# A change to a kernel

A Trainium2 kernel in raw Bass. Each change is traced through the code before it is run; then its result is given, and at the end why.

## The inputs

From the reference program:

~~~python
D_MODEL = 1024
BATCH = 1
SEQ = 512
DEPTH = 1
HEAD_DIM = 64
NSA_HEADS = 8
NSA_KV_GROUPS = 2
NSA_HPG = NSA_HEADS // NSA_KV_GROUPS
CMP_BLOCK = 32
CMP_STRIDE = 16
CMP_HIDDEN = 256
SEL_BLOCK = 64
SEL_TOPK = 16
NSA_WINDOW = 512
Q_BLOCK = 128
FORCE_SCORE = 1e6
DIL_GROUPS = ((128, 1), (512, 4), (2048, 16))
DIL_HPG = 4
DIL_HEADS = DIL_HPG * len(DIL_GROUPS)
DIL_BLOCK = 128
D_FF = -(-8 * D_MODEL // (3 * 256)) * 256
NSA_Q = NSA_HEADS * HEAD_DIM
NSA_KV = 3 * 2 * NSA_KV_GROUPS * HEAD_DIM
NSA_GATE = NSA_HEADS * 3
DIL_QKV = 3 * DIL_HEADS * HEAD_DIM
MERGE_GATE = 2 * D_MODEL
IN_SPLITS = tuple(int(c) for c in np.cumsum([NSA_Q, NSA_KV, NSA_GATE, DIL_QKV]))
D_IN = NSA_Q + NSA_KV + NSA_GATE + DIL_QKV + MERGE_GATE
NSA_OUT = NSA_HEADS * HEAD_DIM
DIL_OUT = DIL_HPG * HEAD_DIM
N_ALIBI = NSA_HEADS + DIL_HEADS
EPS = 1e-6
NEG_INF = -1e30
TINY = 1e-30
kernel_name = "hybrid_nsa_dilated_alibi_trunk"
_drawn_inputs = setup_inputs
def setup_inputs(seed: int = 0) -> dict:
    key = jax.random.key(seed)
    ks = jax.random.split(key, 16)
    def nrm(k, shape, fan):
        return jax.random.normal(k, shape, jnp.float32) * (fan ** -0.5)
    def gain(k, shape):
        return 1.0 + 0.01 * jax.random.normal(k, shape, jnp.float32)
    return {
        "x": jax.random.normal(ks[0], (BATCH, SEQ, D_MODEL), jnp.float32),
        "norm_mix": gain(ks[1], (DEPTH, D_MODEL)),
        "w_in": nrm(ks[2], (DEPTH, D_MODEL, D_IN), D_MODEL),
        "pe_k": 0.1 * jax.random.normal(ks[3], (DEPTH, CMP_BLOCK, HEAD_DIM), jnp.float32),
        "pe_v": 0.1 * jax.random.normal(ks[4], (DEPTH, CMP_BLOCK, HEAD_DIM), jnp.float32),
        "w_ck1": nrm(ks[5], (DEPTH, CMP_BLOCK * HEAD_DIM, CMP_HIDDEN), CMP_BLOCK * HEAD_DIM),
        "w_ck2": nrm(ks[6], (DEPTH, CMP_HIDDEN, HEAD_DIM), CMP_HIDDEN),
        "w_cv1": nrm(ks[7], (DEPTH, CMP_BLOCK * HEAD_DIM, CMP_HIDDEN), CMP_BLOCK * HEAD_DIM),
        "w_cv2": nrm(ks[8], (DEPTH, CMP_HIDDEN, HEAD_DIM), CMP_HIDDEN),
        "w_up_nsa": nrm(ks[9], (DEPTH, NSA_OUT, D_MODEL), NSA_OUT),
        "w_up_dil": nrm(ks[10], (DEPTH, DIL_OUT, D_MODEL), DIL_OUT),
        "w_out": nrm(ks[11], (DEPTH, D_MODEL, D_MODEL), D_MODEL),
        "norm_ffn": gain(ks[12], (DEPTH, D_MODEL)),
        "w_ffn_in": nrm(ks[13], (DEPTH, D_MODEL, 2 * D_FF), D_MODEL),
        "w_ffn_out": nrm(ks[14], (DEPTH, D_FF, D_MODEL), D_FF),
        "norm_final": gain(ks[15], (D_MODEL,)),
    }
def setup_inputs(seed=0):
    import zlib
    import numpy as np
    out = dict(_drawn_inputs(seed))
    spreads = {}
    factors = {'norm_mix': 8.0, 'pe_k': 8.0, 'pe_v': 10.514, 'norm_ffn': 33.077, 'norm_final': 32.717}
    for name, (base, spread) in spreads.items():
        noise = np.random.default_rng([zlib.crc32(name.encode()), seed]).standard_normal(out[name].shape)
        drawn = base * np.exp(spread * noise) if base else spread * noise
        out[name] = __import__('jax').numpy.asarray(drawn.astype(out[name].dtype))
    for name, factor in factors.items():
        out[name] = (out[name] * factor).astype(out[name].dtype)
    return out
~~~

## The kernel

This version passes the check below. Parts that the changes do not touch are left out, as marked.

~~~python
from contextlib import ExitStack
import concourse.bass as bass
from concourse import mybir
F32 = mybir.dt.float32
F32R = mybir.dt.float32r
I32 = mybir.dt.int32
ALU = mybir.AluOpType
ACT = mybir.ActivationFunctionType
AX = mybir.AxisListType
P = 128
D = 1024
S = 512
KC = D // P
TT = S // P
HD = 64
NH = 8
# ... lines 17 to 19 left out
FT = FF // P
SEVEN = tuple(range(5, 21))
# ... lines 22 to 27 left out
QSCALE = HD ** -0.5
# ... lines 29 to 34 left out
U_CMP, U_QB, U_KB, U_VB, U_QA, U_KA, U_VA, U_GM, U_UP, U_WO, U_IN, U_OUT = 0, 1, 4, 7, 10, 12, 13, 14, 22, 26, 30, 52
N_UNITS = U_OUT + FT // 2
SLOT = KC * VA_N
# ... lines 38 to 49 left out
def sevens(u):
    return sum(v < u for v in SEVEN)
def plains(u):
    return u - sevens(u)
def schedule():
# ... lines 55 to 90 left out
    halves = []
# ... lines 92 to 101 left out
    halves = [(n, 4 * h) for n in tile for h in range(2)]
# ... lines 103 to 133 left out
TILE_BANK = {}
# ... lines 135 to 157 left out
def trunk(nc, x, norm_mix, w_in, pe_k, pe_v, w_ck1, w_ck2, w_cv1, w_cv2, w_up_nsa, w_up_dil,
          w_out, norm_ffn, w_ffn_in, w_ffn_out, norm_final, out, scratch):
    with ExitStack() as ctx:
        def sem(name):
            return ctx.enter_context(nc.semaphore(name))
        def at(name, shape, offset, dt=F32):
            return nc.alloc_sbuf_tensor_at(name, [P, *shape], dt, offset=offset)
        A = BASE
        E = A + 32768
        Fo = E + 26624
        B = Fo + 10240
        C = B + 6 * 4 * SLOT
        Dd = C + 16384
        G = Dd + 36864
        H = G + 4 * 4400
# ... lines 173 to 199 left out
        ident = at("ident", [P], G)
        dist = at("dist", [S], G + 512, I32)
        cmask = at("cmask", [S], G + 2560)
        mask0 = at("mask0", [256], G + 4608)
        mask2 = at("mask2", [P], G + 5632)
        distc = at("distc", [TT, CMP], G + 6144, I32)
        maskc = at("maskc", [TT, CMP], G + 6656)
        pct = [at(f"pc_t{g}", [S], G + 7168 + 2048 * g) for g in range(2)]
        hs = at("hs", [2, 2, 2 * CMP], G + 11264)
        hrows = at("h_rows", [CH], H + 5120)
        kc = at("kc", [2 * CMP], G + 12288)
        vc = at("vc", [2, HD], G + 4608)
        vcst = at("vc_stack", [4, 2, HD], G + 5120)
        w2k = at("w2k", [2, 2, HD], G + 13056)
        w2v = at("w2v", [2, HD], G + 14080)
        crows = at("crows", [P], G + 14592)
        cst = at("cst", [2, 32], G + 15104)
        cvec = at("cvec", [48], G + 15360)
        gate = at("gate", [TT, NH * 3], G + 15552)
        st = at("st", [4, 8], G + 15936)
        ust = at("ust", [2, 4, TT], G + 16064)
        dm = at("dm", [NG, TT, 4], G + 16192)
        tok = at("tok", [TT, 2, 4], G + 16416)
        dmx = at("dmx", [3, TT, 2], G + 16544)
        de = at("de", [NG, TT, 2], G + 16640)
        dz = at("dz", [NG, TT, 2], G + 16736)
        dw = at("dw", [NG, TT, 2], G + 16832)
        dwl = at("dwl", [2, TT, 2], G + 16928)
        rrow = at("rrow", [S], H + 12288)
        ones = at("ones", [P], G + 17024)
# ... lines 230 to 239 left out
        actt = at("act_t", [FT, S], A)
        ahi, alo = (at(f"a_{k}", [2, 2, S], A + 45056 + o, F32R) for k, o in (("hi", 0), ("lo", 8192)))
        tg = at("tanh_g", [2, S], A + 61440)
        tm = at("gate_mul", [2, S], A + 65536)
        gfin = at("gfin", [D], G + 512)
        ss_end = at("ss_end", [2], G + 16416)
        sq = at("square", [D], H)
        gs = at("gate_scaled", [2, S], H + 4096)
        xg = at("xg", [TT, D], Dd)
        ahi7 = [[at(f"wa_hi{j}", [KC, P], o, F32R), at(f"wa22_hi{j}", [4, P], o2, F32R)]
                for j, o, o2 in ((0, Dd + 32768, G + 4608), (1, H, G + 8704))]
        alo7 = [[at(f"wa_lo{j}", [KC, P], o, F32R), at(f"wa22_lo{j}", [4, P], o2, F32R)]
                for j, o, o2 in ((0, H + 8192, G + 6656), (1, H + 14464, G + 10752))]
        shi7, slo7 = ([r[j][:, 0:2048].rearrange("p (b k n) -> p b k n", b=4, k=4) for j in range(2)] for r in (whi, wlo))
        s7 = [at(f"weight_sums{j}", [4, 4, P], B + 4 * SLOT * (4 + j)) for j in range(2)]
# ... lines 255 to 264 stand in the diff
        x_in = [sem(f"x_in{q}") for q in range(4)]
        first_raw = [sem(f"first_raw{q}") for q in range(4)]
        second_hi, second_lo, ss_dve = sem("second_hi"), sem("second_lo"), sem("ss_dve")
        pe_rows_in = sem("pe_rows_in")
        rows_in, w2_in, gfin_in, x2_in = sem("rows_in"), sem("w2_in"), sem("gfin_in"), sem("x2_in")
        wck_in = [sem("wck_k_in"), sem("wck_v_in")]
        raw_full = [sem("raw_full0"), sem("raw_full1")]
        hi_done, lo_done, w_used = sem("hi_done"), sem("lo_done"), sem("w_used")
        pool_step, consts_ready = sem("pool_step"), sem("consts_ready")
        dve_step = sem("dve_step")
        rows_turned, cvec_ready = sem("rows_turned"), sem("cvec_ready")
        pe_rows_turned, codes_ready, ss_added = sem("pe_rows_turned"), sem("codes_ready"), sem("ss_added")
        ss_ready, n_turned, n_hi, n_lo = (sem(k) for k in ("ss_ready", "n_turned", "n_hi", "n_lo"))
        first_hi, first_lo = (sem(k) for k in ("first_hi", "first_lo"))
        r_ready, r_spread, rrow_ready, ones_ready = (
            sem(k) for k in ("r_ready", "r_spread", "rrow_ready", "ones_ready"))
        cmp_tile_evac, rhalf_ready = sem("cmp_tile_evac"), sem("rhalf_ready")
        tile_ready, tile_evac_act, tile_evac_dve = (sem(k) for k in ("tile_ready", "tile_evac_act", "tile_evac_dve"))
        gm_tanh = sem("gm_tanh")
        cmp_tile_ready, blk_zeroed, blk_same, blk_cross, h_ready, h_tanh, h_rows_ready, h_spun, hs_ready = (
            sem(k) for k in ("cmp_tile_ready", "blk_zeroed", "blk_same", "blk_cross", "h_ready",
                              "h_tanh", "h_rows_ready", "h_spun", "hs_ready"))
        kv_ready, kv_evac = sem("kv_ready"), sem("kv_evac")
        v_rows_out = [sem("v_rows1_out"), sem("v_rows2_out")]
        v_rows_in = [sem("v_rows1_in"), sem("v_rows2_in")]
        ds_ready, ds_max, ds_exp, dstat_out, dstat_in, de_sub, de_exp, dw_ready, dw_out, dw_in = (
            sem(k) for k in ("ds_ready", "ds_max", "ds_exp", "dstat_out", "dstat_in", "de_sub", "de_exp",
                             "dw_ready", "dw_out", "dw_in"))
        dp_ready, dt_ready, dt_evac, do_ready, do_evac = (
            sem(k) for k in ("dp_ready", "dt_ready", "dt_evac", "do_ready", "do_evac"))
        cs_ready, cs_added, cs_sub, cs_exp, cp_ready, ct_ready, pct_ready = (
            sem(k) for k in ("cs_ready", "cs_added", "cs_sub", "cs_exp", "cp_ready", "ct_ready", "pct_ready"))
        cbias_ready, vc_zeroed, vc_ready = (sem(k) for k in ("cbias_ready", "vc_zeroed", "vc_ready"))
        gate_tanh, gate_ready = sem("gate_tanh"), sem("gate_ready")
        s_ready, s_max, s_exp, p_ready, t_ready, t_evac, o_ready, y_evac = (
            sem(k) for k in ("s_ready", "s_max", "s_exp", "p_ready", "t_ready", "t_evac", "o_ready", "y_evac"))
        k_hi, k_lo, q_hi, q_lo = (sem(k) for k in ("k_hi", "k_lo", "q_hi", "q_lo"))
# ... lines 302 to 309 stand in the diff
        gu_ready, g_scaled, gu_tanh, gt_mul, gu_free = (
            sem(k) for k in ("gu_ready", "g_scaled", "gu_tanh", "gt_mul", "gu_free"))
        a_hi, a_lo, fo_ready, x3_sum, x3_ss, fin_ready, out_done = (
            sem(k) for k in ("a_hi", "a_lo", "fo_ready", "x3_sum", "x3_ss", "fin_ready", "out_done"))
        xg_ready, x3_early, r3_ready, last_ready, eps_ready, part_ready, root_ready = (
            sem(k) for k in ("xg_ready", "x3_early", "r3_ready", "last_ready", "eps_ready", "part_ready", "root_ready"))
        def slot_view(ring, u, k, n):
            return ring[u % 2][:, 0:k * n].rearrange("p (k n) -> p k n", k=k)
        def unit_used(u):
            if u == U_CMP:
# ... lines 320 to 324 left out
            if u < U_IN - 1:
                return w_used, u - U_WO + 1
            return wo_ready, 2 * TT
        def last_parts():
            whole = [(t, slice(512 * half, 512 * half + 512), ps[2 * t + half][:]) for t in range(TT) for half in range(2)]
            return whole[:7] + [(3, slice(512 + 256 * q, 768 + 256 * q), ps[q][:, 0:256]) for q in range(2)]
        def rows_of(g):
            return slice(HD * g, HD * g + HD)
# ... lines 333 to 339 left out
        def blk_part(eng, a, g, s):
            rows = slice(HD * s, HD * s + HD)
            src = ctmp[HD * g:HD * g + HD, a, :].rearrange("p (s q c) -> p s q c", s=2, q=8)[:, s]
            code = cvec[rows, 16 + PP * a:32 + PP * a].rearrange("p (b q) -> p b q", q=8)
            for b in range(2):
                ins = eng.tensor_tensor(
                    blk[a][rows, 8 * b:8 * b + 8, g, 0:31], src[:, :, b:b + 31],
                    code[:, b, :].unsqueeze(2).to_broadcast([HD, 8, 31]), ALU.add)
            return ins
        def multiplied(u):
            return (m_done, 7 * sevens(u) + 7) if u in SEVEN else (gu_ready, plains(u) + 2)
        block = ctx.enter_context(nc.Block())
        @block.sync
        def _(sp_):
            w_in_v = w_in[0].rearrange("(k p) n -> p k n", p=P)
            def load(u):
                if u >= 2:
                    sp_.wait_ge(lo_done, u - 1)
# ... lines 358 to 374 left out
                elif u < U_WO:
                    cols = slice(256 * (u - U_UP), 256 * (u - U_UP) + 256)
# ... lines 377 to 382 left out
                else:
                    dst = slot_view(raw, u, 2, D)
                    for k in range(2):
                        r = 256 * (u - U_WO) + P * k if u < U_IN else 256 * (u - U_OUT) + P * k
                        w = w_out if u < U_IN else w_ffn_out
# ... lines 388 to 443 left out
            def load_in(s, j, count):
                sp_.wait_ge(lo_done, count)
# ... lines 446 to 457 left out
            def load_out(i, s):
                sp_.wait_ge(lo_done, i * 2 + (U_OUT + s - 1))
# ... lines 460 to 467 left out
            sp_.wait_ge(m_done, 7 * len(SEVEN))
# ... lines 469 to 480 left out
        def _(pool):
# ... lines 482 to 514 left out
            for r in range(4):
                rows = slice(CMP * r, CMP * r + CMP)
                pool.tensor_copy(vcst[rows, r, :, :], vc[rows, :, :]).then_inc(vc_ready, 1)
            for f in range(KC):
                pool.wait_ge(m_hi, f + 1)
                pool.tensor_tensor(mlo[:, f, :], mt[:, f % 2, 2, :], mhi[:, f, :].bitcast(F32),
                                   ALU.subtract).then_inc(m_lo, 1)
            pool.wait_ge(h_lo, 2 * TT)
            pool.wait_ge(lo_done, U_IN + 3)
            h_f, l_f = hhi[:].bitcast(F32), hlo[:].bitcast(F32)
            first, second = slice(0, 4), slice(4, 8)
            early, late = slice(0, 256), slice(256, 512)
            link(pool.tensor_tensor(t7[:, 2], h_f[:, second, late], h_f[:, first, late], ALU.subtract))
            link(pool.tensor_tensor(t7[:, 2], t7[:, 2], l_f[:, second, late], ALU.add))
            pool.tensor_tensor(t7[:, 2], t7[:, 2], l_f[:, first, late], ALU.subtract).then_inc(t_made, 1)
            pool.wait_ge(t_made, 1)
            link(pool.tensor_tensor(t7[:, 1], t7[:, 2], h_f[:, first, early], ALU.add))
            pool.tensor_tensor(t7[:, 1], t7[:, 1], l_f[:, first, early], ALU.add).then_inc(t_made, 1)
            pool.wait_ge(t_made, 2)
            link(pool.tensor_tensor(t7[:, 3], h_f[:, second, early], t7[:, 1], ALU.subtract))
            pool.tensor_tensor(t7[:, 3], t7[:, 3], l_f[:, second, early], ALU.add).then_inc(t_made, 1)
            for u in SEVEN:
                k, s = sevens(u), u % 2
                w = slot_view(raw, s, KC, 256)
                pool.wait_ge(raw_full[s], raw_count(U_IN + u))
                if u - 2 in SEVEN:
# ... lines 541 to 554 stand in the diff
            def split_hi(u):
                act.wait_ge(raw_full[u % 2], raw_count(u))
                if u >= 2:
                    act.wait_ge(*unit_used(u - 2))
                n = unit_parts(u)[1]
                act.copy(whi[u % 2][:, 0:n], raw[u % 2][:, 0:n]).then_inc(hi_done, 1)
            for row, src in ((0, norm_mix[0]), (8, norm_ffn[0])):
                act.dma_start(crows[row:row + 8, :], src.rearrange("(a b) -> a b", b=P)).then_inc(rows_in, 16)
            for row, src in ((32, pe_k), (48, pe_v)):
                act.dma_start(crows[row:row + PP, :],
                              src[0].rearrange("(a two) d -> a (two d)", two=2)).then_inc(pe_rows_in, 16)
            def first_split_hi(q):
                part = slice(512 * q, 512 * q + 512)
                act.wait_ge(first_raw[q], 16)
                act.copy(whi[0][:, part], raw[0][:, part]).then_inc(hi_done if q == 3 else first_hi, 1)
            def second_split_hi(h):
                part = slice(1024 * h, 1024 * h + 1024)
                act.wait_ge(raw_full[1], raw_count(U_CMP + 1))
                act.copy(whi[1][:, part], raw[1][:, part]).then_inc(hi_done if h else second_hi, 1)
# ... lines 574 to 580 left out
            def turned_hi(k):
                act.wait_ge(n_turned, k + 1)
                act.activation(nhi[:, k, :], ps[k % 4][:], ACT.Copy, scale=cvec[:, k:k + 1]).then_inc(n_hi, 1)
# ... lines 584 to 603 left out
            def tile(n):
# ... lines 605 to 612 left out
                elif by_act(n):
# ... lines 614 to 616 left out
                    if u == U_VA:
                        act.activation(gate[:, a, :], b[:, 256:VA_N], ACT.Tanh, scale=rhalf[:, 0, a:a + 1]).then_inc(gate_tanh, 1)
# ... lines 619 to 621 left out
                    act.activation(dst, b[:, 0:256], ACT.Copy, scale=st[:, 3, a:a + 1]).then_inc(tile_evac_act, 1)
            def gate_of_merge(n):
                act.wait_ge(tile_evac_dve, evac_count(n))
                f = 2 * (TILES[n][0] - U_GM) + TILES[n][1]
                act.activation(gm[:, f, :], gm[:, f, :], ACT.Tanh, scale=0.5).then_inc(gm_tanh, 1)
            def cmp_hidden():
                act.wait_ge(h_ready, 1)
                act.activation(th[:], ps[2][:, 0:CH], ACT.Tanh, scale=0.5).then_inc(h_tanh, 1)
            def cmp_spin():
                act.wait_ge(h_spun, 1)
                act.copy(hs[:].rearrange("p m kv c -> p (m kv c)"), ps[3][:, 0:CH]).then_inc(hs_ready, 1)
            def k_parts_hi():
                act.wait_ge(tile_evac_dve, evac_count(LAST_TILE[U_KA]))
                act.wait_ge(dt_ready, 16)
                act.copy(khl[:, 0], ka[:]).then_inc(k_hi, 1)
            def q_parts_hi(j):
# ... lines 638 to 641 left out
                act.copy(qhl[j % 2][:, 0], qa[:, j]).then_inc(q_hi, 1)
# ... lines 643 to 652 left out
            def y_split_hi(part):
                if part == 0:
                    act.wait_ge(do_evac, 4)
                    act.wait_ge(t_ready, 2 * NSA_N)
                    act.copy(yhi[:, 4:6, :], yb[:]).then_inc(y_hi, 1)
                    act.wait_ge(y_evac, 3)
                    act.copy(yhi[:, 0:3, :], ya[:, 0:3, :]).then_inc(y_hi, 1)
                else:
                    act.wait_ge(y_evac, 4)
                    act.copy(yhi[:, 3, :], ya[:, 3, :]).then_inc(y_hi, 1)
            for job, n in SCHEDULE:
# ... lines 664 to 669 left out
                elif job == "dil_scores":
                    g, tiles = DIL_STEPS[n % 4]
                    for hh in range(2):
                        act.wait_ge(ds_max, 2 * n + hh + 1)
                        for i in tiles:
                            a, b = dil_cuts(g)[i]
                            ins = act.activation(dp[:, hh, a:b], dp[:, hh, a:b], ACT.Exp, scale=-1.0,
# ... lines 677 to 681 left out
                elif job == "dil_turn":
# ... lines 683 to 686 left out
                    for hh in range(2):
                        if hh:
                            act.wait_ge(dt_ready, 2 * n + 2)
                        act.copy(pt[:, n % 2, hh, 0:w], ps[2 + hh][:, 0:w]).then_inc(dt_evac, 1)
# ... lines 691 to 693 left out
                elif job == "cmp_turn":
                    for g in range(2):
                        act.wait_ge(ct_ready, g + 1)
                        act.copy(pct[g][:], ps[g][:]).then_inc(pct_ready, 1)
# ... lines 698 to 707 left out
                elif job == "turn":
# ... lines 709 to 712 left out
                    for r in range(2):
                        act.wait_ge(t_ready, 2 * n + r + 1)
                        act.copy(npt[:, n % 2, r, :], ps[4 + r][:]).then_inc(t_evac, 1)
# ... lines 716 to 719 left out
            for f in range(KC):
# ... lines 721 to 723 left out
                act.copy(mhi[:, f, :], mt[:, f % 2, 2, :]).then_inc(m_hi, 1)
            for u in range(U_WO + 1, U_IN + 1):
# ... lines 726 to 731 left out
            for t in range(TT):
                for half in range(2):
                    act.wait_ge(h_turned, 2 * t + half + 1)
                    for k in range(4 * half, 4 * half + 4):
                        ins = act.activation(hhi[:, k, P * t:P * t + P], ps[2 * t + half][:, P * (k % 4):P * (k % 4) + P],
                                             ACT.Copy, scale=cvec[:, 8 + k:9 + k])
# ... lines 738 to 740 left out
            def unit_hi(u):
                s = u % 2
                act.wait_ge(raw_full[s], raw_count(U_IN + u))
                if u >= 2:
                    act.wait_ge(*multiplied(u - 2))
                else:
                    act.wait_ge(gu_ready, 1)
                act.copy(whi[s][:, 0:2048], raw[s][:, 0:2048]).then_inc(hi_done, 1)
            def plain_hi(u):
                s = u % 2
                act.wait_ge(raw_full[s], raw_count(U_IN + u))
                same = [v for v in SEVEN if v < u and v % 2 == s]
                if same:
                    act.wait_ge(m_done, 7 * sevens(same[-1]) + 3)
# ... lines 755 to 775 stand in the diff
                else:
                    act.wait_ge(t1_made, 3)
                act.copy(thi[:, b], t7[:, b]).then_inc(t_hi, 1)
            unit_hi(1)
            square_x2(2)
            square_x2(3)
            unit_hi(2)
            tanh_gate(0)
            tanh_gate(1)
            unit_hi(3)
            act.wait_ge(x2_out, 16)
            part_of_t(0, 2)
            part_of_t(1, 1)
            tanh_gate(2)
            unit_hi(4)
# ... lines 791 to 804 stand in the diff
            tanh_gate(FT - 1)
            act.wait_ge(gu_free, 24)
            with act.Fori(0, FT // 4) as i:
                for s in range(2):
                    o = 1 - s
                    act.wait_ge(w_used, i * 2 + (s + 3))
                    act.copy(ahi[:, o, :, :], actt[:, bass.ds(i * 4 + (2 * s + 2), 2), :]).then_inc(a_hi, 1)
                    act.wait_ge(raw_full[o], i * 32 + raw_count(U_OUT + 1 + s))
                    act.copy(whi[o][:, 0:2048], raw[o][:, 0:2048]).then_inc(hi_done, 1)
            def square(n):
# ... lines 815 to 820 left out
            def root(t):
# ... lines 822 to 824 left out
                act.activation(st[:, 1, t:t + 1], total, ACT.Sqrt, scale=1.0 / D,
                               bias=st[:, 0, 4 + t:5 + t]).then_inc(root_ready, 1)
            def final_scale(t):
                act.wait_ge(xg_ready, t + 1)
                act.wait_ge(r3_ready, t + 1)
                act.activation(xg[:, t, :], xg[:, t, :], ACT.Copy, scale=st[:, 3, t:t + 1]).then_inc(fin_ready, 1)
# ... lines 831 to 845 left out
            act.activation(xg[:, 3, 0:512], xg[:, 3, 0:512], ACT.Copy, scale=st[:, 3, 3:4]).then_inc(fin_ready, 1)
# ... lines 847 to 849 left out
        def _(dve):
# ... lines 851 to 855 left out
            def split_lo(u):
                dve.wait_ge(hi_done, u + 1)
                n = unit_parts(u)[1]
                dve.tensor_tensor(wlo[u % 2][:, 0:n], raw[u % 2][:, 0:n], whi[u % 2][:, 0:n].bitcast(F32),
                                  ALU.subtract).then_inc(lo_done, 1)
# ... lines 861 to 873 left out
            def spread_r(norm, bank):
                dve.wait_ge(r_spread, norm + 1)
                dve.tensor_copy(rrow[:], ps[bank][:]).then_inc(rrow_ready, 1)
# ... lines 877 to 881 left out
            def first_split_lo(q):
                part = slice(512 * q, 512 * q + 512)
                if q == 3:
                    dve.wait_ge(hi_done, 1)
                else:
                    dve.wait_ge(first_hi, q + 1)
                dve.tensor_tensor(wlo[0][:, part], raw[0][:, part], whi[0][:, part].bitcast(F32),
                                  ALU.subtract).then_inc(lo_done if q == 3 else first_lo, 1)
            def second_split_lo(h):
                part = slice(1024 * h, 1024 * h + 1024)
                if h:
                    dve.wait_ge(hi_done, U_CMP + 2)
# ... lines 894 to 896 left out
                ins.then_inc(lo_done if h else second_lo, 1)
            def turned_x_lo(k):
                dve.wait_ge(n_hi, k + 1)
                dve.scalar_tensor_tensor(out=nlo[:, k, :], in0=ps[k % 4][:], scalar=cvec[:, k:k + 1],
                                         in1=nhi[:, k, :].bitcast(F32), op0=ALU.mult, op1=ALU.subtract).then_inc(n_lo, 1)
# ... lines 902 to 967 left out
            def gate_of_merge(n):
                dve.wait_ge(tile_ready, n - 1)
                dve.scalar_tensor_tensor(out=gm[:, 2 * (TILES[n][0] - U_GM) + TILES[n][1], :], in0=ps[TILE_BANK[n]][:],
                                         scalar=1.0, in1=rrow[:], op0=ALU.mult, op1=ALU.mult).then_inc(tile_evac_dve, 1)
            def tile(n):
# ... lines 973 to 982 left out
                elif u == U_VA:
                    dve.wait_ge(gate_tanh, a + 1)
                    dve.tensor_scalar(gate[:, a, :], gate[:, a, :], 0.5, 0.5, ALU.mult, ALU.add).then_inc(gate_ready, 1)
                elif not by_act(n):
# ... lines 987 to 1002 left out
                    scale = QSCALE if u < U_KB or U_QA <= u < U_KA else 1.0
# ... lines 1004 to 1093 left out
            def cmp_scores():
# ... lines 1095 to 1105 left out
                dve.tensor_tensor(s3, s3, cst[:, 0].unsqueeze(2).to_broadcast([P, 32, CMP]),
                                  ALU.subtract).then_inc(cs_sub, 1)
# ... lines 1108 to 1133 left out
            def scale(n):
# ... lines 1135 to 1158 left out
            def y_split_lo(part):
                for k in ((0, 1), (2,))[part]:
                    a, b, src = ((4, 6, yb[:]), (0, 3, ya[:, 0:3, :]), (3, 4, ya[:, 3:4, :]))[k]
                    dve.wait_ge(y_hi, k + 1)
                    dve.tensor_tensor(ylo[:, a:b, :], src, yhi[:, a:b, :].bitcast(F32), ALU.subtract).then_inc(y_lo, 1)
            for job, n in SCHEDULE:
# ... lines 1165 to 1186 left out
                elif job == "parts_of_k":
                    dve.wait_ge(k_hi, 1)
                    dve.tensor_tensor(khl[:, 1], ka[:], khl[:, 0].bitcast(F32), ALU.subtract).then_inc(k_lo, 1)
                elif job == "parts_of_q":
                    dve.wait_ge(q_hi, n + 1)
                    dve.tensor_tensor(qhl[n % 2][:, 1], qa[:, n], qhl[n % 2][:, 0].bitcast(F32), ALU.subtract).then_inc(q_lo, 1)
                elif job == "reduce":
                    reduce(n)
                elif job == "scale":
                    scale(n)
# ... lines 1197 to 1221 left out
            for u in range(U_WO + 1, U_IN + 1):
# ... lines 1223 to 1225 left out
            dve.sem_inc(gu_free, 2)
            dve.sem_inc(gu_tanh, 2)
# ... lines 1228 to 1242 left out
            h_low(TT - 1)
            def unit_lo(u):
                s = u % 2
                dve.wait_ge(hi_done, U_IN + u + 1)
                dve.tensor_tensor(wlo[s][:, 0:2048], raw[s][:, 0:2048], whi[s][:, 0:2048].bitcast(F32),
                                  ALU.subtract).then_inc(lo_done, 1)
            def plain_lo(u):
                k, s = sevens(u), u % 2
                w = slot_view(raw, s, KC, 256)
                dve.wait_ge(wa_hi, 2 * k + 1)
# ... lines 1253 to 1304 stand in the diff
            link(dve.tensor_scalar(rhalf[:, 1, :], st[:, 3, 0:4], 0.5, None, ALU.mult))
            unit_lo(2)
            spread_r(1, 2)
            scaled_gate(0)
            gated(0)
            scaled_gate(1)
            gated(1)
            unit_lo(3)
            t1 = t7[:, 0]
            dve.tensor_tensor(t1, hhi[:, 0:4, 256:512].bitcast(F32), hhi[:, 0:4, 0:256].bitcast(F32),
                              ALU.subtract).then_inc(t1_made, 1)
# ... lines 1316 to 1318 left out
            dve.tensor_tensor(t1, t1, hlo[:, 0:4, 0:256].bitcast(F32), ALU.subtract).then_inc(t1_made, 1)
            scaled_gate(2)
            gated(2)
            unit_lo(4)
            dve.wait_ge(t_made, 3)
            t_order = (2, 1, 3, 0)
            def part_of_t_lo(n):
                b = t_order[n]
                dve.wait_ge(t_hi, n + 1)
                dve.tensor_tensor(tlo[:, b], t7[:, b], thi[:, b].bitcast(F32), ALU.subtract).then_inc(t_lo, 1)
            part_of_t_lo(0)
            part_of_t_lo(1)
            for u in range(4, FT):
# ... lines 1332 to 1352 stand in the diff
            scaled_gate(FT - 1)
            gated(FT - 1)
            dve.wait_ge(gu_free, 24)
            with dve.Fori(0, FT // 4) as i:
                for s in range(2):
                    o = 1 - s
                    dve.wait_ge(a_hi, i * 2 + (s + 2))
                    dve.tensor_tensor(alo[:, o, :, :], actt[:, bass.ds(i * 4 + (2 * s + 2), 2), :],
                                      ahi[:, o, :, :].bitcast(F32), ALU.subtract).then_inc(a_lo, 1)
                    dve.wait_ge(hi_done, i * 2 + (U_OUT + 2 + s))
                    dve.tensor_tensor(wlo[o][:, 0:2048], raw[o][:, 0:2048], whi[o][:, 0:2048].bitcast(F32),
                                      ALU.subtract).then_inc(lo_done, 1)
            dve.wait_ge(gfin_in, 16)
            dve.wait_ge(h_lo, 2 * TT)
            def residual_part(n):
                t, cols, bank = last_parts()[n]
# ... lines 1369 to 1371 left out
                dve.scalar_tensor_tensor(out=x2[:, t, cols], in0=bank, scalar=rhalf[:, 1, t:t + 1], in1=x2[:, t, cols],
# ... lines 1373 to 1394 left out
            def gained(t, first, cols=slice(0, D)):
# ... lines 1396 to 1417 left out
            gained(3, 7, slice(0, 512))
            residual_part(7)
            gained(3, 8, slice(512, 768))
            residual_part(8)
            part_mean(3)
            gained(3, 9, slice(768, 1024))
# ... lines 1424 to 1428 left out
        def _(pe):
            def split_product(dst, w, x_, start, stop):
# ... lines 1431 to 1454 left out
            def compression_tiles():
                for k in range(KC):
                    w = [[slot_view(r, U_CMP, KC, 256)[:, k, P * a:P * a + P] for a in range(2)] for r in (whi, wlo)]
                    if k == 6:
                        pe.wait_ge(hi_done, 1)
# ... lines 1460 to 1464 left out
                    if k == 6:
                        pe.wait_ge(lo_done, 1)
# ... lines 1467 to 1482 left out
            def tile(n, steps=range(KC)):
                u, a = TILES[n]
                bank = TILE_BANK[n]
                if steps[0] == 0:
                    if a == 0:
                        pe.wait_ge(hi_done, u + 1)
                        if n == 2:
                            pe.wait_ge(second_lo, 1)
                        else:
                            pe.wait_ge(lo_done, u + 1)
# ... lines 1493 to 1497 left out
                for k in steps:
                    if n == 2 and k == 4:
                        pe.wait_ge(lo_done, u + 1)
# ... lines 1501 to 1702 left out
            for f in range(KC):
# ... lines 1704 to 1706 left out
                if f % 2 == 0:
                    pe.wait_ge(hi_done, u + 1)
                    pe.wait_ge(lo_done, u + 1)
# ... lines 1710 to 1721 left out
            def to_tokens(act_pairs, w_pairs, tiles, first, last, done, between=None, halves=(0, 1), ended=()):
                for t in tiles:
                    for half in halves:
# ... lines 1725 to 1742 left out
            for c in range(4):
                pe.wait_ge(m_hi, 2 * c + 2)
                pe.wait_ge(m_lo, 2 * c + 2)
                pe.wait_ge(hi_done, U_WO + c + 1)
                pe.wait_ge(lo_done, U_WO + c + 1)
# ... lines 1748 to 1754 left out
            def ffn_first():
                pe.wait_ge(hi_done, U_IN + 1)
                pe.wait_ge(lo_done, U_IN + 1)
                for tokens, ready in ((slice(0, 256), TT), (slice(256, S), 2 * TT)):
# ... lines 1759 to 1768 left out
            def plain_unit(u, between=None):
                s = u % 2
                pe.wait_ge(hi_done, U_IN + u + 1)
                pe.wait_ge(lo_done, U_IN + u + 1)
                pe.wait_ge(gu_free, u + 1)
                for half in range(2):
                    for k in range(KC):
                        w = [slot_view(r, s, KC, 256)[:, k, P * half:P * half + P] for r in (whi, wlo)]
                        ins = split_product(ps[4 * s + half][:], w, (hhi[:, k, :], hlo[:, k, :]), k == 0, k == KC - 1)
                        if between and half == 0 and k == 4:
                            between()
                ins.then_inc(gu_ready, 1)
            def seven_unit(u):
                k, s = sevens(u), u % 2
                a = 4 * s
                early, late = slice(0, 256), slice(256, 512)
                def product(bank, c, w, x_):
                    for j in range(4):
                        ins = split_product(ps[bank][:, c:c + 256], [v[:, j, :] for v in w], [v[:, j, :] for v in x_],
                                            j == 0, j == 3)
                    ins.then_inc(m_done, 1)
                def plain(lo, hi):
                    return [v[s][0][:, lo:hi, :] for v in (ahi7, alo7)]
                def summed(b):
                    return [v[s][:, b] for v in (shi7, slo7)]
                def turned(lo, tokens):
                    return [v[:, lo:lo + 4, tokens] for v in (hhi, hlo)]
                def mixed(b):
# ... lines 1797 to 1815 stand in the diff
                if u in SEVEN:
                    seven_unit(u)
                else:
                    plain_unit(u)
            def ffn_out(s, tiles, first, last, ended=()):
                return to_tokens((ahi[:, s], alo[:, s]), [slot_view(r, s, 2, D) for r in (whi, wlo)],
                                 tiles, first, last, fo_ready, None, (0, 1), ended)
            pe.wait_ge(hi_done, U_OUT + 1)
            pe.wait_ge(lo_done, U_OUT + 1)
            pe.wait_ge(a_lo, 1)
            pe.wait_ge(gu_free, 23)
            ffn_out(0, (0, 1), True, False)
            pe.wait_ge(gu_free, 24)
            ffn_out(0, (2, 3), True, False).then_inc(w_used, 1)
            pe.wait_ge(hi_done, U_OUT + 2)
            pe.wait_ge(lo_done, U_OUT + 2)
            pe.wait_ge(a_lo, 2)
            ffn_out(1, range(TT), False, False).then_inc(w_used, 1)
            with pe.Fori(1, FT // 4 - 1) as i:
                for s in range(2):
                    pe.wait_ge(hi_done, i * 2 + (U_OUT + s + 1))
                    pe.wait_ge(lo_done, i * 2 + (U_OUT + s + 1))
                    pe.wait_ge(a_lo, i * 2 + (s + 1))
                    ffn_out(s, range(TT), False, False).then_inc(w_used, 1)
            pe.wait_ge(hi_done, N_UNITS - 2)
            pe.wait_ge(lo_done, N_UNITS - 2)
            pe.wait_ge(a_lo, FT // 2 - 2)
            ffn_out(0, range(TT), False, False, ((3, 1),)).then_inc(w_used, 1)
            pe.wait_ge(hi_done, N_UNITS - 1)
            pe.wait_ge(lo_done, N_UNITS - 1)
            pe.wait_ge(a_lo, FT // 2 - 1)
            ffn_out(1, (0, 1), False, False)
            pe.wait_ge(hi_done, N_UNITS)
            pe.wait_ge(lo_done, N_UNITS)
# ... lines 1850 to 1852 left out
            for n, (t, cols, bank) in enumerate(last_parts()):
                if n < 4:
                    continue
                for s in (1, 0):
                    for k in range(2):
                        w = [slot_view(r, s, 2, D)[:, k, cols] for r in (whi, wlo)]
                        ins = split_product(bank, [v[:, s, k, P * t:P * t + P] for v in (ahi, alo)], w,
# ... lines 1860 to 1866 left out
BASE = 16512
# ... lines 1868 to 1887 left out
~~~

## The check

Each version is built for the chip and then run in the instruction-level simulator with its race detector on. The run must end, and the outputs must be finite and agree with the reference within bounds. A version can fail by a data race, a semaphore race, a deadlock, NaN or inf, wrong values, a read of memory that it has not written, or a refusal by the build. The simulator fills memory that was never written with NaN and refuses most reads of bytes that still belong to an earlier tile.

## Change 1, to the kernel above

~~~diff
--- before.py
+++ after.py
@@ -255,10 +255,8 @@
         thi = at("t_hi", [4, 4, 256], C, F32R)
         tlo = at("t_lo", [4, 4, 256], A + 45056, F32R)
         t7 = at("t_sums", [4, 4, 256], A + 45056)
-        m1s = at("m1", [256], A + 65536 + 2048)
+        m1u4u3 = at("m1_u4_u3", [3, 256], G + 12800)
         u2s = at("u2", [256], A + 65536 + 3072)
-        u3s = at("u3", [256], G + 12800)
-        u4s = at("u4", [256], G + 13824)
         x2_kept = nc.dram_tensor("x2_kept", (S, D), F32, kind="Internal").ap()
         twin = [ctx.enter_context(nc.psum_tensor(f"bank{i}", [P, 2, 512], F32)) for i in range(4)]
         ps = [twin[i // 2][:, i % 2, :] for i in range(8)]
@@ -302,8 +300,9 @@
         y_hi, y_lo = sem("y_hi"), sem("y_lo")
         t_made, t1_made, t_hi, t_lo, x2_out, x2_back = (
             sem(k) for k in ("t_made", "t1_made", "t_hi", "t_lo", "x2_out", "x2_back"))
-        wa_hi, wa_lo, s_sums, m_done, m1_out, u_sums = (
-            sem(k) for k in ("wa_hi", "wa_lo", "s_sums", "m_done", "m1_out", "u_sums"))
+        wa_hi, wa_lo, s_sums, m_done, s_hi, s_lo, m1_out, u2_made, u4u3_made, g_sums, up_sums = (
+            sem(k) for k in ("wa_hi", "wa_lo", "s_sums", "m_done", "s_hi", "s_lo", "m1_out", "u2_made", "u4u3_made",
+                             "g_sums", "up_sums"))
         ab_ready, m_sum, m_hi, m_lo = (sem(k) for k in ("ab_ready", "m_sum", "m_hi", "m_lo"))
         wo_ready, x2_sum, x2_ss, h_turned, h_hi, h_lo = (
             sem(k) for k in ("wo_ready", "x2_sum", "x2_ss", "h_turned", "h_hi", "h_lo"))
@@ -541,14 +540,14 @@
                     pool.wait_ge(m_done, 7 * sevens(u - 2) + 5)
                 else:
                     pool.wait_ge(*multiplied(u - 2))
-                pool.tensor_tensor(s7[s][:, 2], w[:, 0:4, 0:P], w[:, 0:4, P:256], ALU.subtract).then_inc(s_sums, 1)
+                pool.tensor_tensor(s7[s][:, 0], w[:, 0:4, P:256], w[:, 4:8, P:256], ALU.add).then_inc(s_sums, 1)
+                pool.wait_ge(s_sums, 4 * k + 1)
+                pool.tensor_tensor(s7[s][:, 1], s7[s][:, 0], w[:, 0:4, 0:P], ALU.subtract).then_inc(s_sums, 1)
                 if u - 2 in SEVEN:
                     pool.wait_ge(m_done, 7 * sevens(u - 2) + 6)
-                pool.tensor_tensor(s7[s][:, 0], w[:, 0:4, P:256], w[:, 4:8, P:256], ALU.add).then_inc(s_sums, 1)
+                pool.tensor_tensor(s7[s][:, 2], w[:, 0:4, 0:P], w[:, 0:4, P:256], ALU.subtract).then_inc(s_sums, 1)
+                pool.wait_ge(*multiplied(u - 2))
                 pool.wait_ge(s_sums, 4 * k + 2)
-                pool.tensor_tensor(s7[s][:, 1], s7[s][:, 0], w[:, 0:4, 0:P], ALU.subtract).then_inc(s_sums, 1)
-                pool.wait_ge(*multiplied(u - 2))
-                pool.wait_ge(s_sums, 4 * k + 3)
                 pool.tensor_tensor(s7[s][:, 3], w[:, 4:8, 0:P], s7[s][:, 1], ALU.subtract).then_inc(s_sums, 1)
         @block.scalar
         def _(act):
@@ -755,21 +754,24 @@
                 w = slot_view(raw, s, KC, 256)
                 act.copy(ahi7[s][0][:], w[:, :, 0:P]).then_inc(wa_hi, 1)
                 act.copy(ahi7[s][1][:], w[:, 4:8, P:256]).then_inc(wa_hi, 1)
-            def sums_hi(u):
-                s = u % 2
-                act.wait_ge(*multiplied(u - 2))
-                act.wait_ge(s_sums, 4 * sevens(u) + 4)
-                act.copy(shi7[s], s7[s][:]).then_inc(hi_done, 1)
+            def sums_hi(u, half):
+                s, k = u % 2, sevens(u)
+                if not half:
+                    act.wait_ge(*multiplied(u - 2))
+                act.wait_ge(s_sums, 4 * k + 4)
+                pair = slice(2 * half, 2 * half + 2)
+                act.copy(shi7[s][:, pair], s7[s][:, pair]).then_inc(hi_done if half else s_hi, 1)
             def keep_m1(u):
                 k = sevens(u)
                 act.wait_ge(m_done, 7 * k + 1)
                 if k:
-                    act.wait_ge(u_sums, 7 * k - 5)
-                act.copy(m1s[:], ps[4 * (u % 2)][:, 0:256]).then_inc(m1_out, 1)
+                    act.wait_ge(u2_made, k)
+                    act.wait_ge(g_sums, k)
+                act.copy(m1u4u3[:, 0, :], ps[4 * (u % 2) + 1][:, 0:256]).then_inc(m1_out, 1)
             def tanh_gate(u):
                 s = u % 2
                 act.wait_ge(g_scaled, u + 1)
-                act.activation(ps[4 * s][:], gs[:, s, :], ACT.Tanh, scale=0.5).then_inc(gu_tanh, 1)
+                act.activation(ps[4 * s + (1 if u in SEVEN else 2)][:], gs[:, s, :], ACT.Tanh, scale=0.5).then_inc(gu_tanh, 1)
             def part_of_t(n, b):
                 if b:
                     act.wait_ge(t_made, n + 1)
@@ -791,14 +793,23 @@
             part_of_t(2, 3)
             part_of_t(3, 0)
             for u in range(4, FT):
-                if u + 1 in SEVEN:
-                    plain_hi(u + 1)
                 if u in SEVEN:
                     keep_m1(u)
-                tanh_gate(u - 1)
-                if u + 1 in SEVEN:
-                    sums_hi(u + 1)
+                    tanh_gate(u - 1)
+                    if u + 1 in SEVEN:
+                        plain_hi(u + 1)
+                    else:
+                        unit_hi(u + 1)
+                    if u + 1 in SEVEN:
+                        sums_hi(u + 1, 0)
+                        sums_hi(u + 1, 1)
+                elif u + 1 in SEVEN:
+                    plain_hi(u + 1)
+                    tanh_gate(u - 1)
+                    sums_hi(u + 1, 0)
+                    sums_hi(u + 1, 1)
                 else:
+                    tanh_gate(u - 1)
                     unit_hi(u + 1)
             act.wait_ge(m_done, 7 * len(SEVEN))
             act.copy(ahi[:, 0, :, :], actt[:, 0:2, :]).then_inc(a_hi, 1)
@@ -1253,52 +1264,56 @@
                 dve.tensor_tensor(alo7[s][0][:], w[:, :, 0:P], ahi7[s][0][:].bitcast(F32), ALU.subtract).then_inc(wa_lo, 1)
                 dve.wait_ge(wa_hi, 2 * k + 2)
                 dve.tensor_tensor(alo7[s][1][:], w[:, 4:8, P:256], ahi7[s][1][:].bitcast(F32), ALU.subtract).then_inc(wa_lo, 1)
-            def sums_lo(u):
-                s = u % 2
-                dve.wait_ge(hi_done, U_IN + u + 1)
-                dve.tensor_tensor(slo7[s], s7[s][:], shi7[s].bitcast(F32), ALU.subtract).then_inc(lo_done, 1)
-            def early_sums(u):
+            def sums_lo(u, half):
+                s, pair = u % 2, slice(2 * half, 2 * half + 2)
+                if half:
+                    dve.wait_ge(hi_done, U_IN + u + 1)
+                else:
+                    dve.wait_ge(s_hi, sevens(u) + 1)
+                dve.tensor_tensor(slo7[s][:, pair], s7[s][:, pair], shi7[s][:, pair].bitcast(F32),
+                                  ALU.subtract).then_inc(lo_done if half else s_lo, 1)
+            def halves(v):
+                return v.rearrange("p (b c) -> p b c", b=2)
+            def up_sum(u):
+                return halves(twin[2 * (u % 2) + 1].rearrange("p b c -> p (b c)")[:, 256:768])
+            def u2_sum(u):
                 k, a = sevens(u), 4 * (u % 2)
                 dve.wait_ge(m1_out, k + 1)
-                dve.wait_ge(m_done, 7 * k + 3)
-                dve.tensor_tensor(ps[a][:, 256:512], ps[a][:, 256:512], m1s[:], ALU.add).then_inc(u_sums, 1)
                 dve.wait_ge(m_done, 7 * k + 4)
-                dve.tensor_tensor(u2s[:], ps[a + 1][:, 0:256], m1s[:], ALU.add).then_inc(u_sums, 1)
-            def late_sums(u):
+                dve.tensor_tensor(u2s[:], ps[a + 1][:, 256:512], m1u4u3[:, 0, :], ALU.add).then_inc(u2_made, 1)
+            def u4u3_sums(u):
                 k, a = sevens(u), 4 * (u % 2)
-                dve.wait_ge(u_sums, 7 * k + 2)
-                dve.wait_ge(m_done, 7 * k + 5)
-                dve.tensor_tensor(u3s[:], ps[a + 2][:, 0:256], u2s[:], ALU.add).then_inc(u_sums, 1)
-                dve.wait_ge(u_sums, 7 * k + 3)
+                dve.wait_ge(u2_made, k + 1)
                 dve.wait_ge(m_done, 7 * k + 6)
-                dve.tensor_tensor(ps[a + 3][:, 256:512], ps[a + 3][:, 0:256], u3s[:], ALU.add).then_inc(u_sums, 1)
-                dve.tensor_tensor(u4s[:], ps[a + 3][:, 0:256], u2s[:], ALU.add).then_inc(u_sums, 1)
-                dve.tensor_tensor(ps[a + 2][:, 256:512], ps[a + 2][:, 256:512], u3s[:], ALU.add).then_inc(u_sums, 1)
-            def halves(v):
-                return v.rearrange("p (b c) -> p b c", b=2)
+                if k:
+                    dve.wait_ge(up_sums, k)
+                dve.tensor_tensor(m1u4u3[:, 1:3, :], halves(ps[a + 3][:]),
+                                  u2s[:].unsqueeze(1).to_broadcast([P, 2, 256]), ALU.add).then_inc(u4u3_made, 1)
             def scaled_gate(u):
                 s = u % 2
                 if u in SEVEN:
                     k = sevens(u)
-                    dve.wait_ge(u_sums, 7 * k + 5)
+                    dve.wait_ge(u4u3_made, k + 1)
                     dve.wait_ge(m_done, 7 * k + 7)
-                    dve.tensor_tensor(ps[4 * s + 1][:, 256:512], ps[4 * s + 1][:, 256:512], u4s[:], ALU.add).then_inc(u_sums, 1)
-                    dve.wait_ge(u_sums, 7 * k + 7)
-                    dve.tensor_tensor(halves(gs[:, s, :]), twin[2 * s][:, :, 256:512], halves(rrow[:]), ALU.mult).then_inc(g_scaled, 1)
+                    gate = halves(ps[4 * s][:])
+                    dve.tensor_tensor(gate, gate, m1u4u3[:, 0:2, :], ALU.add).then_inc(g_sums, 1)
+                    dve.wait_ge(g_sums, k + 1)
+                    dve.tensor_tensor(gs[:, s, :], ps[4 * s][:], rrow[:], ALU.mult).then_inc(g_scaled, 1)
+                    dve.tensor_tensor(up_sum(u), up_sum(u), m1u4u3[:, 2:3, :].to_broadcast([P, 2, 256]),
+                                      ALU.add).then_inc(up_sums, 1)
                 else:
                     dve.wait_ge(gu_ready, plains(u) + 2)
                     dve.tensor_tensor(gs[:, s, :], ps[4 * s][:], rrow[:], ALU.mult).then_inc(g_scaled, 1)
             def gated(u):
                 s = u % 2
                 dve.wait_ge(gu_tanh, u + 3)
-                dve.scalar_tensor_tensor(out=tm[:, 0, :], in0=ps[4 * s][:], scalar=1.0, in1=gs[:, s, :],
+                dve.scalar_tensor_tensor(out=tm[:, 0, :], in0=ps[4 * s + (1 if u in SEVEN else 2)][:], scalar=1.0, in1=gs[:, s, :],
                                          op0=ALU.add, op1=ALU.mult).then_inc(gt_mul, 1)
                 dve.wait_ge(gt_mul, u + 3)
                 if u in SEVEN:
-                    dve.tensor_tensor(halves(actt[:, u, :]), twin[2 * s + 1][:, :, 256:512], halves(tm[:, 0, :]),
-                                      ALU.mult).then_inc(gu_free, 1)
-                else:
-                    dve.tensor_tensor(actt[:, u, :], ps[4 * s + 1][:], tm[:, 0, :], ALU.mult).then_inc(gu_free, 1)
+                    dve.wait_ge(up_sums, sevens(u) + 1)
+                up = up_sum(u) if u in SEVEN else halves(ps[4 * s + 1][:])
+                dve.tensor_tensor(halves(actt[:, u, :]), up, halves(tm[:, 0, :]), ALU.mult).then_inc(gu_free, 1)
             unit_lo(1)
             dve.wait_ge(x2_ss, TT)
             rsqrt(st[:, 1, 0:4], st[:, 1, 4:8], st[:, 3, 0:4], st[:, 3, 4:8], (r_ready, 2))
@@ -1332,21 +1347,20 @@
                 scaled_gate(u - 1)
                 if u == 4:
                     part_of_t_lo(2)
-                    gated(u - 1)
+                gated(u - 1)
+                if u + 1 in SEVEN:
                     plain_lo(u + 1)
-                    part_of_t_lo(3)
-                else:
-                    if u + 1 in SEVEN:
-                        plain_lo(u + 1)
-                    gated(u - 1)
+                    if u == 4:
+                        part_of_t_lo(3)
                 if u in SEVEN:
-                    early_sums(u)
+                    u2_sum(u)
                 if u + 1 in SEVEN:
-                    sums_lo(u + 1)
+                    sums_lo(u + 1, 0)
+                    sums_lo(u + 1, 1)
                 else:
                     unit_lo(u + 1)
                 if u in SEVEN:
-                    late_sums(u)
+                    u4u3_sums(u)
             dve.wait_ge(a_hi, 1)
             dve.tensor_tensor(alo[:, 0, :, :], actt[:, 0:2, :], ahi[:, 0, :, :].bitcast(F32),
                               ALU.subtract).then_inc(a_lo, 1)
@@ -1797,19 +1811,19 @@
                     return [v[:, b] for v in (thi, tlo)]
                 pe.wait_ge(wa_lo, 2 * k + 2)
                 pe.wait_ge(gu_free, u + 1)
-                product(a, 0, plain(0, 4), turned(0, early))
+                product(a + 1, 0, plain(0, 4), turned(0, early))
                 pe.wait_ge(t_lo, 3)
                 product(a + 2, 256, [v[s][1][:] for v in (ahi7, alo7)], mixed(3))
+                product(a, 0, plain(4, 8), turned(4, early))
+                pe.wait_ge(s_lo, k + 1)
+                pe.wait_ge(t_lo, 4)
                 pe.wait_ge(m1_out, k + 1)
-                product(a, 256, plain(4, 8), turned(4, early))
+                product(a + 1, 256, summed(1), mixed(1))
+                product(a + 3, 0, summed(0), mixed(0))
                 pe.wait_ge(hi_done, U_IN + u + 1)
                 pe.wait_ge(lo_done, U_IN + u + 1)
-                pe.wait_ge(t_lo, 4)
-                product(a + 1, 0, summed(1), mixed(1))
-                product(a + 2, 0, summed(2), mixed(2))
-                product(a + 3, 0, summed(0), mixed(0))
-                pe.wait_ge(u_sums, 7 * k + 2)
-                product(a + 1, 256, summed(3), turned(4, late))
+                product(a + 3, 256, summed(2), mixed(2))
+                product(a, 256, summed(3), turned(4, late))
             ffn_first()
             plain_unit(1, lambda: spread_r(1, 2))
             for u in range(2, FT):
~~~

### Trace

1. Hunks in order.
 - SBUF: `m1s`, `u3s` and `u4s` go. `m1u4u3` [3,256] arrives at G+12800, 3072 bytes. `u2s` stays.
 - Semaphores: `u_sums` goes. `s_hi`, `s_lo`, `u2_made`, `u4u3_made`, `g_sums` and `up_sums` arrive.
 - Pool: `s7` slices are made in the order 0, 1, 2, 3.
 - ACT: `sums_hi` is in two halves, `keep_m1` reads bank a+1, `tanh_gate` writes bank a+1 (SEVEN) or a+2 (plain), and the loop is reordered.
 - DVE: `sums_lo` is in halves; there are new `u2_sum`, `u4u3_sums`, `scaled_gate` and `gated`, with a new loop order.
 - PE: products move to new banks and a new order, with waits on `s_lo` and `m1_out`.

2. Do the bytes of `m1u4u3` collide? It spans G+12800 to G+15872. `wa22_lo1` ends at 10752+2048 = 12800, so it touches without overlap. Row 0 covers part of `w2k`, row 1 covers the rest of `w2k`, `w2v` and part of `crows`, and row 2 (14848 to 15872) covers the rest of `crows`, `cst`, `cvec` and most of `gate`. `st` starts at 15936 and is untouched. The live question is `cvec`: its last printed readers are the `hhi` activations with `scale=cvec[:, 8+k:9+k]`. PE needs the finished h parts before any product of unit 5, and row 2 is first written after `m_done` 6 of unit 5. Those reads are therefore ordered. `rhalf` is allocated in left-out lines, but it lives to the end; the listed tensors leave 16992 to 17024 free for it and nothing free below 15872.

3. Algebra. The products are: bank a+1 [0:256] = M1, a+2 upper = A22·T4, a lower = A12·B21, a+1 upper = S2T2, a+3 lower = S1T1, a+3 upper = S3T3, a upper = S4·B22. `u2s` = S2T2+M1. `u4u3_sums` over `halves(ps[a+3])` gives row 1 = S1T1+U2 = U4 and row 2 = S3T3+U2 = U3. Gate gets rows 0:2, so M1+A12·B21 and U4+S4·B22. `up_sum` takes flat 256:768 of `twin[2s+1]`: bank a+2 upper and bank a+3 lower, each plus U3. The old code computed these same four results. The values agree.

4. Accumulation bits. The Trainium skill's PSUM page says a first matmul clears the bits of the whole bank, on the quadrants that it writes, but not the data. Each bank holding two products has the first group closed before the second starts: a+1 (products 1, 4), a (3, 7), a+3 (5, 6). No open sum is broken.

5. Bank conflicts for unit 5, k=0, a=4. ACT reads bank 5 after `m_done` 1 while PE writes banks 6 and 4; PE returns to bank 5 only after `pe.wait_ge(m1_out, k + 1)`. DVE reads bank 5 after `m_done` 4 while PE writes bank 7. DVE reads bank 7 after `m_done` 6 while PE writes bank 4. Bank 4 is added to after `m_done` 7. Then ACT writes tanh to bank 5 while DVE adds into banks 6 and 7. All are disjoint or ordered.

6. Does tanh in bank a+2 for plain units meet another user? Unit 0 writes bank 2, which `spread_r(1, 2)` also uses. DVE copies bank 2 to `rrow` before `scaled_gate(0)`, and ACT waits `g_scaled` 1 from that later DVE instruction; VectorE's queue is strict FIFO. PE's spread into bank 2 was awaited by `r_spread`. Unit 1 writes bank 6, last read by `h_low(TT - 1)` earlier on DVE. Unit 3's tanh in bank 6 is read by `gated(3)`, giving `gu_free` 6, which unit 5 awaits as u+1 = 6.

7. The tail. Unit 20 uses banks 0 to 3, and `gated(20)` makes `gu_free` 23 before `ffn_out(0, (0, 1), ...)` writes banks 0 to 3. Unit 21's tanh is in bank 6; banks 4 to 7 wait for 24. That closes too.

8. The pool order. `s7[j]` sits at B+4·SLOT·(4+j), plausibly the very bytes of `wlo[j]`, so a slice may be rewritten only after its product ends. PE now reads summed 1 at product 4, 0 at 5, 2 at 6, 3 at 7. Pool writes 0 and 1 after +5, 2 after +6, 3 after +7. This matches. The wait for `4 * k + 2` before slice 3 can be passed with slice 2's increment outstanding, but a later Pool instruction needs every core to have finished the earlier one, so the count 2 cannot be reached without slice 1. Slice 1 reads slice 0 behind the wait for `4 * k + 1`.

9. The split halves. `sums_hi` waits for `s_sums` 4k+4 before either half, so an in-place `slo7` pair cannot disturb Pool's read of slice 1. Pair 0 of `slo7` is written after `s_hi` k+1, while ACT may still read pair 1: disjoint. PE uses slices 1 and 0 after `s_lo`, and 2 and 3 after `lo_done`. `hi_done` and `lo_done` still rise once per unit.

10. Reuse of the small buffers. ACT overwrites row 0 for unit 6 (k=1) after `u2_made` 1 and `g_sums` 1, both reads of unit 5's M1. DVE rewrites rows 1 and 2 after `up_sums` 1, with `g_sums` awaited earlier. `u2s` is rewritten after `scaled_gate` has awaited `u4u3_made`. `ahi7` reuse waits for product 3 of u-1; the plain operands are still products 1 to 3.

11. Deadlock at u=4: DVE does `scaled_gate(3)`, T part 2, `gated(3)`, `plain_lo(5)`, T part 3. ACT does `plain_hi(5)`, `tanh_gate(3)`, with nothing pending on later DVE work. At u=6, ACT `keep_m1(6)` needs `m_done` 8 and `g_sums` 1. PE's first product needs `wa_lo` 4 and `gu_free` 7, both from DVE trip 5; `g_sums` comes first in DVE trip 6. `gated(5)` then gets its tanh. PE's `s_lo` 2 came from DVE trip 5. At u=20, `unit_hi(21)` waits on unit 19 only, and `unit_lo(21)` follows it. No cycle appears.

12. Operands. Each two-input VectorE instruction has at most one PSUM input. Writes to PSUM are fp32. `up_sum` crosses a bank boundary, as the earlier `twin` reads did. `twin[...].rearrange` is called on the handle without a slice, a form the printed kernel has not used; it is a small build risk. The local name `gate` shadows only inside `scaled_gate`. Semaphores total about 149 as listed, below the 256 on the core, of which some are reserved.

13. Weighing: no fault was followed to failure. The riskiest new access is row 2 of `m1u4u3` over `cvec` and `gate`, closed by `dve.wait_ge(m_done, 7 * k + 6)` standing behind all h work. The next is PE's second write into bank a+1, closed by `pe.wait_ge(m1_out, k + 1)`. The forecast is a pass, with the residue on the bare handle's rearrange and hidden lines.

Verdict before the run: it passes the check (chance of passing: 86 in 100).

### Result

The version passed the check. It also gave the right result on a Trainium2 chip.

## Why change 1 passed

A near version failed with a data race:

~~~text
RaceCondition: Single-core race (core 0)
WRITE(w_lo1_56) without proper synchronization with prior op READ(weight_sums1_147) which is Pool instruction #48, but this WRITE is only synchronized with Pool instructions through #46.
Prior Instruction I-508 :  PL TensorTensor wait:S[s_sums]>=2 out=[dt.float32@weight_sums1_147_set+1536:[[2048, 128], [1, 512]]] in=[dt.float32@w_raw1_52_set+1024:[[2240, 128], [256, 4], [1, 128]], dt.float32@weight_sums1_147_set+512:[[2048, 128], [1, 512]]] op=AluOpType.subtract  update:S[s_sums]++1
[cut]
~~~

From that version to this one (the hunks that bear on the fault; 9 others are left out):

~~~diff
--- before.py
+++ after.py
@@ -758,5 +759,5 @@
                 if not half:
                     act.wait_ge(*multiplied(u - 2))
-                act.wait_ge(s_sums, 4 * k + 2 * half + 2)
+                act.wait_ge(s_sums, 4 * k + 4)
                 pair = slice(2 * half, 2 * half + 2)
                 act.copy(shi7[s][:, pair], s7[s][:, pair]).then_inc(hi_done if half else s_hi, 1)
~~~

The place that could break most easily is the first half of the split. `slo7` is a view of `wlo`, and the message reports a write to `w_lo1` racing a read of `weight_sums1`, so those two share bytes. Pool's last instruction, `s7[s][:, 3] = w[:, 4:8, 0:P] - s7[s][:, 1]`, still reads slice 1, which lies in pair 0. DVE's `sums_lo(u, 0)` overwrites pair 0 after `s_hi`, so `s_hi` has to stand behind that read.

The passing version does this with `act.wait_ge(s_sums, 4 * k + 4)` for both halves. All four Pool slices are complete before ACT copies, and DVE waits for ACT.

The near version waited for `4 * k + 2 * half + 2`, which is 2 for the first half at k=0. Its prior instruction I-508 waits `S[s_sums]>=2`, writes `weight_sums1` at +1536 (slice 3) and reads it at +512 (slice 1). The message says the write is ordered only through Pool #46, with the read at #48. That count covers slices 0 and 1 only. The writer is likely `sums_lo(5, 0)`; its instruction is cut off.

The deciding rule comes from code and message: an in-place result may be written only when its engine is ordered after the last reader of the old bytes.

The trace in hindsight. Step 9 decided it: both halves wait for `4k+4`, which protects Pool's read of slice 1.

Step 2 is false in "nothing free below 15872". `kc` ends at G+12544 and `w2k` starts at G+13056, and `wa22_lo1` fills that gap only up to G+12800. Apart from `m1u4u3` itself, the listed tensors leave the 256 bytes from G+12800 to G+13056. Step 10 is false in "product 3 of u-1". `same[-1]` has the same parity, so the wait is for product 3 of unit u-2.

Step 8 guessed that `s7` shares bytes with `wlo`; the message supports it. Its sentence that a later Pool instruction needs every core to have finished the earlier one holds only for the completion of the later one: a core may start it while other cores are still on the earlier one. The conclusion about count 2 rests on completion alone and stands. Step 6 leaned on the left-out body of `h_low`, and step 2 on where `rhalf` is placed. The pass settles the doubt over `rearrange` on the bare `twin` handle.

To carry over. When a split-off half overwrites its own source in place, check that the overwrite stands behind the last instruction reading any slice of that half, and not only behind the instructions that produced it.
